# A change to a kernel

A Trainium2 kernel in raw Bass. Each change is traced through the code before it is run; then its result is given, and at the end why.

## The inputs

From the reference program:

~~~python
D_MODEL = 1024
BATCH = 1
SEQ = 256
DEPTH = 1
CHUNK = 64
N_MEM = 256
EPS = 1e-6
ROPE_THETA = 10000.0
RET_HEADS = 4
RET_DK = 64
RET_DV = 128
SWA_HEADS = 4
SWA_KV_HEADS = 2
SWA_DH = 64
SWA_WINDOW = 128
SWA_WIN_CHUNKS = SWA_WINDOW // CHUNK
MEM_HEADS = 4
MEM_DH = 64
N_EXPERTS = 32
TOP_K = 4
D_EXPERT = D_MODEL
SWIGLU_LIMIT = 7.0
SWIGLU_ALPHA = 1.702
MOE_BLOCK = 256
RET_QK_W = RET_HEADS * RET_DK
RET_V_W = RET_HEADS * RET_DV
SWA_Q_W = SWA_HEADS * SWA_DH
SWA_KV_W = SWA_KV_HEADS * SWA_DH
MEM_Q_W = MEM_HEADS * MEM_DH
MEM_KV_W = 2 * MEM_HEADS * MEM_DH
MIX_WIDTH = RET_V_W + SWA_Q_W + MEM_Q_W
IN_SPLITS = (RET_QK_W, RET_QK_W, RET_V_W, RET_V_W, SWA_Q_W, SWA_KV_W, SWA_KV_W, MEM_Q_W)
IN_WIDTH = RET_QK_W * 2 + RET_V_W * 2 + SWA_Q_W + SWA_KV_W * 2 + MEM_Q_W
kernel_name = "hybrid_retention_swa_memory_moe_block"
_drawn_inputs = setup_inputs
def setup_inputs(seed: int = 0) -> dict:
    key = jax.random.key(seed)
    ks = jax.random.split(key, 24)
    f32 = jnp.float32
    nrm = lambda k, shape, s: jax.random.normal(k, shape, f32) * s
    gain = lambda k, shape: 1.0 + 0.02 * jax.random.normal(k, shape, f32)
    x = jax.random.normal(ks[0], (BATCH, SEQ, D_MODEL), f32)
    mem = jax.random.normal(ks[1], (BATCH, N_MEM, D_MODEL), f32)
    offsets = jax.random.randint(ks[2], (BATCH, 1), 0, 64, dtype=jnp.int32) * CHUNK
    positions = (offsets + jnp.arange(SEQ, dtype=jnp.int32)[None, :]).astype(jnp.int32)
    return {
        "x": x,
        "mem": mem,
        "positions": positions,
        "g_mix": gain(ks[3], (DEPTH, D_MODEL)),
        "g_mem": gain(ks[4], (DEPTH, D_MODEL)),
        "w_in": nrm(ks[5], (DEPTH, D_MODEL, IN_WIDTH), D_MODEL ** -0.5),
        "w_mem_kv": nrm(ks[6], (DEPTH, D_MODEL, MEM_KV_W), D_MODEL ** -0.5),
        "swa_q_gain": gain(ks[7], (DEPTH, SWA_DH)),
        "swa_k_gain": gain(ks[8], (DEPTH, SWA_DH)),
        "swa_sinks": nrm(ks[9], (DEPTH, SWA_HEADS), 0.5),
        "mem_q_gain": gain(ks[10], (DEPTH, MEM_DH)),
        "mem_k_gain": gain(ks[11], (DEPTH, MEM_DH)),
        "w_out": nrm(ks[12], (DEPTH, MIX_WIDTH, D_MODEL), MIX_WIDTH ** -0.5),
        "g_ffn": gain(ks[13], (DEPTH, D_MODEL)),
        "w_router": nrm(ks[14], (DEPTH, D_MODEL, N_EXPERTS), D_MODEL ** -0.5),
        "b_router": nrm(ks[15], (DEPTH, N_EXPERTS), 0.01),
        "w_up": nrm(ks[16], (DEPTH, N_EXPERTS, D_MODEL, 2 * D_EXPERT), D_MODEL ** -0.5),
        "b_up": nrm(ks[17], (DEPTH, N_EXPERTS, 2 * D_EXPERT), 0.01),
        "w_down": nrm(ks[18], (DEPTH, N_EXPERTS, D_EXPERT, D_MODEL), D_EXPERT ** -0.5),
        "b_down": nrm(ks[19], (DEPTH, N_EXPERTS, D_MODEL), 0.01),
    }
def setup_inputs(seed=0):
    import zlib
    import numpy as np
    out = dict(_drawn_inputs(seed))
    spreads = {}
    factors = {'g_mem': 7.977,
     'swa_q_gain': 19.191,
     'swa_k_gain': 27.685,
     'swa_sinks': 8.0,
     'mem_q_gain': 6.196,
     'mem_k_gain': 5.577,
     'b_up': 36.727,
     'b_down': 42.49,
     'g_ffn': 4.505,
     'b_router': 7.242}
    for name, (base, spread) in spreads.items():
        noise = np.random.default_rng([zlib.crc32(name.encode()), seed]).standard_normal(out[name].shape)
        drawn = base * np.exp(spread * noise) if base else spread * noise
        out[name] = __import__('jax').numpy.asarray(drawn.astype(out[name].dtype))
    for name, factor in factors.items():
        out[name] = (out[name] * factor).astype(out[name].dtype)
    return out
~~~

## The kernel

This version passes the check below. Parts that the changes do not touch are left out, as marked.

~~~python
from contextlib import ExitStack
import numpy as np
import concourse.bass as bass
from concourse import mybir
P = 128
CHUNK = 64
EPS = 1e-6
ROPE_THETA = 10000.0
RET_HEADS, RET_DV = 4, 128
SWA_HEADS, SWA_KV_HEADS = 4, 2
MEM_HEADS = 4
DH = 64
# ... lines 13 to 19 left out
SLOTS = 64
RING = 12
# ... lines 22 to 35 left out
CONST_COLS = 0
# ... lines 37 to 39 left out
KEPT_CONSTS, EARLY_CONSTS = CONST_AT["row"][1], CONST_AT["before"][1]
# ... lines 41 to 46 left out
def shape_constants(n_experts):
# ... lines 48 to 68 left out
    pair = np.arange(18) % (n_experts // 2)
    put("row", p[:, None] % n_experts - 2.0 * pair[None, :])
    return c
def layer_kernel(nc, x, mem, x_turned, mem_turned, positions, w_mq, w_in, w_mem_kv, small_params, w_out_rows, w_router, w_moe, b_up,
                 b_down, constants, out):
    _, S, D = x.shape
    E = w_router.shape[2]
    F = b_up.shape[2] // 2
    TILES = S // P
    KD = D // P
    KF = F // P
    PAIRS = E // 2
    BLOCKS = S // SLOTS
    N = 512
# ... lines 83 to 86 left out
    H2_BANKS, H2_LAST = (2, 7, 5, 6), 3
    ROUTE_BANKS = (2, 5)
    FIRST_GATHER_BANKS, GATHER_BANKS = (6, 7), (1, 3)
    DOWN_BANKS, TURN_BANKS, BACK_BANK = (0, 2), (0, 1), 2
    RESULT_BANKS = (4, 5, 6, 7)
    assert (S, D, F, E) == (256, 1024, 1024, P // 4) and mem.shape[1] == S
    MIX_CHUNKS = 8
    UP_CHUNKS = KD
    DOWN_CHUNKS = KF // 2
    PAIR_CHUNKS = UP_CHUNKS + DOWN_CHUNKS
    TWOS = PAIR_CHUNKS // 2
# ... lines 98 to 102 left out
    with ExitStack() as ctx:
        def sb(name, shape, dt=F32):
            return ctx.enter_context(nc.sbuf_tensor(name, shape, dt))
        def sem(name):
            return ctx.enter_context(nc.semaphore(name))
        psum = ctx.enter_context(nc.psum_tensor("psum", [P, 8, N], F32))
# ... lines 109 to 126 left out
        xy = carve(TILES * D).rearrange("p (t d) -> p t d", t=TILES)
        const = carve(KEPT_CONSTS)
        bup_rows = carve(N)
        gatesT = tiles(carve(TILES * P))
# ... lines 131 to 133 left out
        rs_ffn = carve(TILES)
        sel_and_gated = carve(2 * TILES * P)
        sel, gated = (tiles(a) for a in (sel_and_gated[:, 0:TILES * P], sel_and_gated[:, TILES * P:]))
        back = tiles(carve(TILES * P))
        expert_start = at[0]
        XT_cols, actT_cols, Y, sig = carve(KD * P), carve(KF * P), carve(D), carve(N)
# ... lines 140 to 154 left out
        logits, chosen, spared, powers, spots = (tiles(router[:, i * TILES * E:(i + 1) * TILES * E]) for i in range(5))
        iota_one = router[:, TILES * E * 5:]
        ones, before, small, late_const = borrowed(Y, P, P, 224, CONST_COLS - EARLY_CONSTS)
# ... lines 158 to 189 left out
        slots = [ring[:, s, :] for s in range(RING)]
        two_slots = [ring[:, s:s + 2, :].rearrange("p s c -> p (s c)") for s in range(0, RING, 2)]
# ... lines 192 to 217 left out
        ident = constant("ident")
# ... lines 219 to 227 left out
        two_in = [sem(f"two_in{d}") for d in range(TWOS)]
        fifth_in, seventh_in, ninth_in, tenth_half_in = (
            sem("fifth_in"), sem("seventh_in"), sem("ninth_in"), sem("tenth_half_in"))
        quarters_in = [sem(f"quarter_in{i}") for i in range(4)]
        half_used = sem("half_used")
        slot_used = sem("slot_used")
# ... lines 234 to 257 left out
            sem("cat_mem"), sem("cat_swa"), sem("ret_gated"), sem("ret_turned"), sem("cat_ret"))
        x2_half, h2_half, h2T_half, xt_first = sem("x2_half"), sem("h2_half"), sem("h2T_half"), sem("xt_first")
        mixed, x2_ready = sem("mixed"), sem("x2_ready")
        h2_turned, h2T_ready, routed, top_ready, top_exp = (
            sem("h2_turned"), sem("h2T_ready"), sem("routed"), sem("top_ready"), sem("top_exp"))
# ... lines 263 to 268 stand in the diff
        sig_ready, act_ready = sem("sig_ready"), sem("act_ready")
        up_done = sem("up_done")
        up_read = sem("up_read")
        gatesT_ready, bdown_used = sem("gatesT_ready"), sem("bdown_used")
        gated_turned, back_ready = sem("gated_turned"), sem("back_ready")
        act_turned, actT_ready = sem("act_turned"), sem("actT_ready")
        down_half, y_ready, combined, y_added = sem("down_half"), sem("y_ready"), sem("combined"), sem("y_added")
        def pair_used(q):
            return q * PAIR_CHUNKS + (MIX_CHUNKS + PAIR_CHUNKS)
        block = ctx.enter_context(nc.Block())
        def overflowing(eng):
            eng.wait_ge(count_ready, 1)
            return eng.value_load(count_i[0:1, 0:1], min_val=0, max_val=S) > SLOTS
        def further_blocks(eng, pair):
            with eng.Fori(0, BLOCKS - 1) as b:
                with eng.Fori(0, PAIRS) as p:
                    pair(b * PAIRS + p, p)
# ... lines 286 to 288 left out
        def _(sp):
            for i, (k0, k1) in enumerate(zip(FIRST_PIECES, FIRST_PIECES[1:])):
                if i > 0:
                    sp.dma_start(hT_and_gains[:, x_piece(i)], x_turned[:, x_piece(i)]).then_inc(xT_in[i], 16)
                part = slice((KD - k1) * N, (KD - k0) * N)
                sp.dma_start(w_group[3][:, part], w_in[3, :, part]).then_inc(swa_w_in[i], 16)
            for t in range(TILES):
                sp.dma_start(xy[:, t], x[0, t * P:(t + 1) * P, :]).then_inc(x_in[t], 16)
            sp.dma_start(pos_i, positions).then_inc(pos_in, 16)
            sp.dma_start(param, small_params).then_inc(params_in, 16)
            sp.dma_start(slots[0][:, 0:2048], w_mq).then_inc(w_mq_in, 16)
# ... lines 300 to 304 left out
            sp.dma_start(before, constants[:, KEPT_CONSTS:EARLY_CONSTS]).then_inc(const_in, 16)
# ... lines 306 to 309 left out
            def two_chunks(idx):
                return w_moe[bass.ds(idx, 1)].rearrange("o r c -> (o r) c")
            def chunk(n):
                return w_moe[n // 2, :, n % 2 * SLOT_COLS:(n % 2 + 1) * SLOT_COLS]
            def first_chunk(j):
                sp.dma_start(slots[j], chunk(j)).then_inc(two_in[j // 2], 16)
# ... lines 316 to 337 left out
            sp.wait_ge(routed, TILES)
            first_chunk(11)
            def wait_used(q, j):
                sp.wait_ge(slot_used, q * PAIR_CHUNKS + (MIX_CHUNKS - PAIR_CHUNKS + j + 1))
            def credit(d):
                for arrived in ((), (), (fifth_in,), (seventh_in,), (ninth_in,), (tenth_half_in, *quarters_in))[d]:
                    sp.sem_inc(arrived, 16)
            def second_pair():
                for j in range(HALVED):
                    for i in range(2):
# ... lines 348 to 352 left out
                        sp.dma_start(slots[j][:, part], chunk(PAIR_CHUNKS + j)[:, part]).then_inc(two_in[j // 2], 16)
                for j in range(HALVED, SINGLES):
                    wait_used(1, j)
                    sp.dma_start(slots[j], chunk(PAIR_CHUNKS + j)).then_inc(two_in[j // 2], 16)
                for d in range(SINGLES // 2, TWOS):
                    wait_used(1, 2 * d + 1)
                    sp.dma_start(two_slots[d], two_chunks(TWOS + d)).then_inc(two_in[d], 16)
                for d in range(TWOS):
                    credit(d)
            def pair(q, p):
                for d in range(TWOS):
# ... lines 364 to 369 stand in the diff
                    wait_used(q, 2 * d + 1)
                    sp.dma_start(two_slots[d], two_chunks(q * TWOS + d)).then_inc(two_in[d], 16)
                for d, arrived in ((2, ((two_in[2],), (fifth_in,))), (3, ((two_in[3],), (seventh_in,))),
                                   (4, ((two_in[4],), (ninth_in,))), (5, ((two_in[5], tenth_half_in), quarters_in))):
                    for i in range(2):
                        wait_used(q, 2 * d + i)
                        src = chunk(q * PAIR_CHUNKS + 2 * d + i)
                        size = SLOT_COLS // len(arrived[i])
                        for k, done in enumerate(arrived[i]):
                            part = slice(k * size, (k + 1) * size)
                            sp.dma_start(slots[2 * d + i][:, part], src[:, part]).then_inc(done, 16)
            def store_result():
                for n in range(2):
                    for t in range(TILES):
                        sp.wait_ge(y_added, 2 * n + t + 1)
# ... lines 385 to 392 stand in the diff
                store_result()
            with sp.Else():
                store_result()
            sp.wait_ge(out_written, 16 * 4)
        @block.gpsimd
        def _(pool):
            count = [0]
            def step(ins):
                count[0] += 1
                ins.then_inc(pool_step, 1)
                pool.wait_ge(pool_step, count[0])
            nc.gpsimd.memset(ones, 1.0).then_inc(ones_ready, 1)
            step(nc.gpsimd.memset(minus_half, -0.5))
            def root(name, summed, done, ss, rs, width):
                n = ss.shape[1]
                pool.wait_ge(summed, done)
                step(nc.gpsimd.tensor_scalar(ss, ss, 1.0 / width, EPS, ALU.mult, ALU.add))
# ... lines 410 to 417 left out
            for t in range(TILES):
                pool.wait_ge(squares["ffn"], t + 1)
                step(nc.gpsimd.tensor_scalar(ss_half[:, t:t + 1], ss_half[:, t:t + 1], 1.0 / D, EPS, ALU.mult, ALU.add))
            for t in range(TILES):
                pool.wait_ge(squares["ffn"], t + 3)
                step(nc.gpsimd.tensor_scalar(ss_ffn[:, t:t + 1], ss_half[:, 2 + t:3 + t], 1.0 / D, ss_half[:, t:t + 1],
                                             ALU.mult, ALU.add))
                nc.gpsimd.tensor_tensor(rs_ffn[:, t:t + 1], ss_ffn[:, t:t + 1], minus_half[:, 0:1], ALU.pow
                                        ).then_inc(rstd["ffn"], 1)
        @block.scalar
        def _(act):
            act.dma_start(hT_and_gains[:, x_piece(0)], x_turned[:, x_piece(0)]).then_inc(xT_in[0], 16)
            def row_squares(name, src, ss, arrived, other):
                for t in range(TILES):
                    act.wait_ge(arrived[t], 16)
# ... lines 433 to 436 left out
            row_squares("x", xy, ss_x, x_in, tmpB)
# ... lines 438 to 483 left out
            for h in range(MEM_HEADS):
                act.wait_ge(mem_max_ready, h + 1)
                for t in range(TILES):
                    c = 2 * h + t
                    nc.scalar.activation(memP[:, h, t], psum[:, HEAD_BANKS[h], t * 256:(t + 1) * 256], ACT.Exp, scale=SCALE,
                                         bias=mem_neg[:, c:c + 1], accum_out=mem_sum[:, c:c + 1]).then_inc(mem_exp, 1)
# ... lines 490 to 496 left out
            for h in range(SWA_HEADS):
                act.wait_ge(swa_max_ready, h + 1)
                for t, (lo, hi) in enumerate(((0, P), (P, 3 * P))):
                    c = 2 * h + t
                    nc.scalar.activation(swaP[:, h, lo:hi], swaP[:, h, lo:hi], ACT.Exp, bias=swa_neg[:, c:c + 1],
                                         accum_out=swa_sum[:, c:c + 1]).then_inc(swa_exp, 1)
                    nc.scalar.activation(swa_sink[:, c:c + 1], parameter("sinks")[:, h:h + 1], ACT.Exp,
                                         bias=swa_neg[:, c:c + 1]).then_inc(swa_exp, 1)
# ... lines 505 to 509 left out
            for t in range(TILES):
                act.wait_ge(ret_read, t + 1)
                nc.scalar.activation(tmpA[:, t * N:(t + 1) * N], psum[:, RET_O_BANKS[t]], ACT.Square
# ... lines 513 to 519 left out
            for n in range(4):
                act.dma_start(bup_rows[n * E:(n + 1) * E, :], b_up[0, :, n * N:(n + 1) * N]).then_inc(bup_in, 16)
# ... lines 522 to 524 left out
            for t in range(TILES):
                act.wait_ge(ret_turned, t + 1)
                nc.scalar.activation(catT[:, 0:4, t * P:(t + 1) * P], psum[:, 5 + t].rearrange("p (h n) -> p h n", h=4),
                                     ACT.Copy).then_inc(cat_ret, 1)
            def square_half(c):
                n, t = c // 2, c % 2
# ... lines 531 to 537 stand in the diff
            square_half(1)
            for t in range(TILES):
                square_half(2 + t)
                act.wait_ge(top_ready, t + 1)
                nc.scalar.activation(powers[:, t], logits[:, t], ACT.Exp, bias=top_neg[:, t:t + 1])
                nc.scalar.activation(top_g[:, t], top_v[:, t, 0:TOP_K], ACT.Exp, bias=top_neg[:, t:t + 1],
                                     accum_out=top_sum[:, t:t + 1]).then_inc(top_exp, 1)
# ... lines 545 to 551 stand in the diff
                    if i == 0:
# ... lines 553 to 560 stand in the diff
                                         psum[:, TURN_BANKS[i]].rearrange("p (k s) -> p k s", k=4), ACT.Copy
                                         ).then_inc(actT_ready, 1)
# ... lines 563 to 575 stand in the diff
        @block.vector
        def _(dve):
            V = nc.vector
            count = [0]
            def step(ins):
                count[0] += 1
                ins.then_inc(dve_step, 1)
                dve.wait_ge(dve_step, count[0])
            def turned_gain(dst, src, gain0, k0, kn, n):
                g = norm_gain[:, gain0 + k0:gain0 + k0 + kn].unsqueeze(2).to_broadcast([P, kn, n])
                return V.tensor_tensor(dst, src.rearrange("p (k n) -> p k n", k=kn), g, ALU.mult)
            for i, k in enumerate(reversed(range(KD))):
                if i in FIRST_PIECES:
                    dve.wait_ge(xT_in[FIRST_PIECES.index(i)], 16)
                V.tensor_scalar(hT[:, k], hT[:, k], norm_gain[:, k:k + 1], None, ALU.mult).then_inc(hT_ready, 1)
            dve.wait_ge(pos_in, 16)
            dve.wait_ge(const_in, 16 * 3)
            step(V.tensor_copy(posf, pos_i))
            for t in range(TILES):
                step(V.tensor_scalar(angle[:, 0, t], constant("inv"), posf[:, t:t + 1], None, ALU.mult))
            step(V.tensor_scalar(turns[:, 0], angle[:, 0], float(1 / (2 * np.pi)), ROUND, ALU.mult, ALU.add))
            step(V.tensor_scalar(turns[:, 1], angle[:, 0], float(1 / (2 * np.pi)), 0.25, ALU.mult, ALU.add))
            step(V.tensor_scalar(turns[:, 1], turns[:, 1], ROUND, None, ALU.add))
            step(V.tensor_scalar(turns[:], turns[:], ROUND, None, ALU.subtract))
            step(V.tensor_copy(angle[:, 1], angle[:, 0]))
            for part in (TWO_PI_HI, TWO_PI_MID, TWO_PI_LO):
                step(V.scalar_tensor_tensor(out=angle[:, 0:2], in0=turns[:], scalar=-part, in1=angle[:, 0:2],
                                            op0=ALU.mult, op1=ALU.add))
            step(V.tensor_scalar(angle[:, 1], angle[:, 1], float(np.pi / 2), None, ALU.add))
# ... lines 605 to 608 left out
            V.tensor_scalar(sin2[:, :, 0:32], angle[:, 2], -1.0, None, ALU.mult)
# ... lines 610 to 612 left out
            step(V.tensor_copy(swa_gain[:, 4:6], parameter("swa_k").unsqueeze(1).to_broadcast([P, 2, DH])))
            dve.wait_ge(rstd["x"], 1)
            for t in range(TILES):
                V.tensor_scalar(cosr[:, t], cos2[:, t], rs_x[:, t:t + 1], None, ALU.mult)
                last = V.tensor_scalar(sinr[:, t], sin2[:, t], rs_x[:, t:t + 1], None, ALU.mult)
            last.then_inc(rotation_ready, 1)
# ... lines 619 to 624 left out
            def head_sums(name, src, ss, done, n):
                dve.wait_ge(squares[name], done)
                V.tensor_reduce(ss, heads(src, n), AX_X, ALU.add).then_inc(sums[name], 1)
# ... lines 628 to 643 left out
            def rotate(dst, src, swapped, cos, sin, n):
                src, dst, swapped = heads(src, n), heads(dst, n), heads(swapped, n)
                for lo, hi in ((0, 32), (32, 64)):
                    last = V.tensor_tensor(swapped[:, :, lo:hi], src[:, :, 32 - lo:64 - lo],
# ... lines 648 to 669 left out
            def gate(t):
                dve.wait_ge(rg_sig, t + 1)
                V.scalar_tensor_tensor(out=rg[:, t], in0=psum[:, 3 + t], scalar=rs_x[:, t:t + 1], in1=rg[:, t],
                                       op0=ALU.mult, op1=ALU.mult).then_inc(rg_ready, 1)
# ... lines 674 to 688 left out
            for h in range(SWA_HEADS):
# ... lines 690 to 695 left out
                V.tensor_scalar(swa_neg[:, 2 * h:2 * h + 2], swa_max[:, 2 * h:2 * h + 2],
                                parameter("sinks")[:, h:h + 1], -1.0, ALU.max, ALU.mult).then_inc(swa_max_ready, 1)
            dve.wait_ge(decay_ready, RET_HEADS)
            for h in range(RET_HEADS):
# ... lines 700 to 702 left out
                V.scalar_tensor_tensor(out=retP[:, h], in0=psum[:, RET_BANKS[h], 0:3 * P], scalar=SCALE,
                                       in1=decay[:, h], op0=ALU.mult, op1=ALU.mult).then_inc(retP_ready, 1)
            for h in range(SWA_HEADS):
# ... lines 706 to 708 left out
                step(V.reciprocal(swa_inv[:, 2 * h:2 * h + 2], swa_inv[:, 2 * h:2 * h + 2]))
                for t, (lo, hi) in enumerate(((0, P), (P, 3 * P))):
                    V.tensor_scalar(swaP[:, h, lo:hi], swaP[:, h, lo:hi], swa_inv[:, 2 * h + t:2 * h + t + 1], None,
                                    ALU.mult).then_inc(swaP_ready, 1)
            for t in range(TILES):
                head_sums("ret", tmpA[:, t * N:(t + 1) * N], ss_ret[:, 4 * t:4 * t + 4], t + 1, 4)
            for t in range(TILES):
                dve.wait_ge(rstd["ret"], t + 1)
                o = tmpB[:, t * N:(t + 1) * N]
                step(V.tensor_tensor(heads(o, 4), heads(psum[:, RET_O_BANKS[t]], 4),
                                     per_head(rs_ret[:, 4 * t:4 * t + 4], 4, RET_DV), ALU.mult))
                V.tensor_tensor(o, o, rg[:, t], ALU.mult).then_inc(ret_gated, 1)
            def add_mixed(c):
                n, t = c // 2, c % 2
                dve.wait_ge(mixed, c + 1)
                parts = ((0, N, x2_ready),) if c < 3 else ((0, N // 2, x2_half), (N // 2, N, x2_ready))
                for lo, hi, ready in parts:
                    part = xy[:, t, n * N + lo:n * N + hi]
                    V.tensor_tensor(part, psum[:, MIXED_BANKS[c], lo:hi], part, ALU.add).then_inc(ready, 1)
            def take_h2(c):
                i, t = c // 2, c % 2
                if c == 3:
# ... lines 731 to 734 left out
                    turned_gain(hT[:, 6:8, t * P:(t + 1) * P], psum[:, H2_LAST, 0:2 * P], 2 * KD, 6, 2, P
# ... lines 736 to 740 left out
            def choose(t):
                dve.wait_ge(routed, t + 1)
                dve.wait_ge(rstd["ffn"], t + 1)
                step(V.scalar_tensor_tensor(out=logits[:, t], in0=psum[:, ROUTE_BANKS[t], 0:E], scalar=rs_ffn[:, t:t + 1],
                                            in1=parameter("b_router"), op0=ALU.mult, op1=ALU.add))
                step(V.max(top_v[:, t], logits[:, t]))
                step(V.memset(top_v[:, t, TOP_K:], GONE))
                step(V.match_replace(spared[:, t], top_v[:, t], logits[:, t], -GONE))
                V.tensor_scalar(chosen[:, t], spared[:, t], -GONE, None, ALU.is_equal).then_inc(chosen_ready, 1)
                V.tensor_scalar(top_neg[:, t:t + 1], top_v[:, t, 0:1], -1.0, None, ALU.mult).then_inc(top_ready, 1)
            def weigh(t):
                dve.wait_ge(top_exp, t + 1)
                step(V.reciprocal(top_inv[:, t:t + 1], top_sum[:, t:t + 1]))
                V.scalar_tensor_tensor(out=gates[:, t], in0=powers[:, t], scalar=top_inv[:, t:t + 1], in1=chosen[:, t],
                                       op0=ALU.mult, op1=ALU.mult).then_inc(gates_ready, 1)
            def build_whose(p):
# ... lines 757 to 762 stand in the diff
            add_mixed(1)
            take_h2(0)
            take_h2(1)
# ... lines 766 to 784 stand in the diff
                        last = V.tensor_scalar(sel[:, t, e * SLOTS:(e + 1) * SLOTS], constant("iota"),
                                               place[:, t, bass.ds(2 * q + e, 1)], rs_ffn[:, t:t + 1],
                                               ALU.is_equal, ALU.mult)
                last.then_inc(sel_ready, 1)
            def build_gated(q, p):
                for t in range(TILES):
                    for e in range(2):
                        last = V.tensor_scalar(gated[:, t, e * SLOTS:(e + 1) * SLOTS], constant("iota"),
                                               place[:, t, bass.ds(2 * q + e, 1)], gates[:, t, bass.ds(2 * p + e, 1)],
                                               ALU.is_equal, ALU.mult)
                last.then_inc(gated_ready, 1)
            def take_gathered(q, i, banks=GATHER_BANKS):
                dve.wait_ge(gathered, 2 * q + (i + 1))
                turned_gain(XT[:, 4 * i:4 * i + 4], psum[:, banks[i]], 2 * KD, 4 * i, 4, P).then_inc(xt_ready, 1)
            for b in range(BLOCKS):
                last = V.tensor_scalar(place[:, :, b * E:(b + 1) * E], spots, -1.0 - b * SLOTS, None, ALU.add)
            step(last)
            weigh(1)
            dve.wait_ge(gathered, 1)
            turned_gain(XT[:, 0:2], psum[:, 6, 0:2 * P], 2 * KD, 0, 2, P).then_inc(xt_first, 1)
            turned_gain(XT[:, 2:4], psum[:, 6, 2 * P:4 * P], 2 * KD, 2, 2, P).then_inc(xt_ready, 1)
            dve.wait_ge(counted, 1)
            step(V.tensor_reduce(count_f, psum[:, 4, 256:256 + E], AX_X, ALU.max))
            V.tensor_copy(count_i, count_f[0:1]).then_inc(count_ready, 1)
            take_gathered(0, 1, FIRST_GATHER_BANKS)
            def pair(q, p, first=False):
                if not first:
                    for i in range(2):
                        take_gathered(q, i)
                build_sel(q + 1)
                if not first:
                    dve.wait_ge(back_ready, q)
                build_gated(q, p)
                for i in range(2):
                    dve.wait_ge(up_done, 4 * q + (2 * i + 1))
                    V.tensor_scalar(glu, psum[:, i], LIMIT, None, ALU.min).then_inc(glu_ready, 1)
                    dve.wait_ge(up_done, 4 * q + (2 * i + 2))
                    V.tensor_scalar(lin, psum[:, 2 + i], LIMIT, -LIMIT, ALU.min, ALU.max).then_inc(up_read, 1)
                    dve.wait_ge(up_read, 2 * q + (i + 1))
                    V.scalar_tensor_tensor(out=lin, in0=lin, scalar=1.0, in1=glu, op0=ALU.add, op1=ALU.mult
                                           ).then_inc(lin1_ready, 1)
                    dve.wait_ge(lin1_ready, 2 * q + (i + 1))
                    dve.wait_ge(sig_ready, 2 * q + (i + 1))
                    V.tensor_tensor(sig, lin, sig, ALU.mult).then_inc(act_ready, 1)
                    if i == 0:
                        dve.wait_ge(act_ready, 2 * q + 1)
                        dve.wait_ge(biased, q + 1)
                        build_whose(p + 1)
            def add_result(done):
                for c in range(4):
                    n, t = c // 2, c % 2
                    dve.wait_ge(combined, done - 3 + c)
                    part = xy[:, t, n * N:(n + 1) * N]
                    V.tensor_tensor(part, psum[:, RESULT_BANKS[c]], part, ALU.add).then_inc(y_added, 1)
# ... lines 839 to 847 left out
        def _(pe):
# ... lines 849 to 874 left out
            def project(n, t, b, done, steps=range(KD), used=0):
# ... lines 876 to 881 left out
                if k == KD - 1:
                    mm.then_inc(done, 1)
# ... lines 884 to 887 left out
            def turn_heads(src, b, groups, done):
# ... lines 889 to 892 left out
                mm.then_inc(done, 1)
# ... lines 894 to 973 left out
            for g in range(2):
                pe.wait_ge(swaPT_ready, 2 * g + 2)
                for c, (t, b) in enumerate(((0, 0), (1, 0), (1, 1))):
                    for r in range(2):
                        h = 2 * g + r
                        first = g * 256 + t * P
                        mm = pe.matmul(psum[r * DH:(r + 1) * DH, 4, first:first + P], sv[:, b, g * DH:(g + 1) * DH],
                                       swaPT[:, h, c * P:(c + 1) * P], start=b == 0, stop=b == t)
            mm.then_inc(swa_read, 1)
            def mix(c, steps):
                n, t = c // 2, c % 2
                for i in steps:
                    k = (6, 7, 4, 5, 0, 1, 2, 3)[i]
                    if i == 4 and n == 0:
                        pe.wait_ge(cat_ret, t + 1)
                    mm = pe.matmul(psum[:, MIXED_BANKS[c]], catT[:, k, t * P:(t + 1) * P],
                                   w_out_sb[n][:, k], start=i == 0, stop=i == KD - 1)
                if i == KD - 1:
                    mm.then_inc(mixed, 1)
            def turn_h2(c):
# ... lines 994 to 998 left out
                for k in range(4):
                    first = (4 * i + k) * P
                    bank, col = (H2_LAST, k - 2) if c == 3 and k >= 2 else (H2_BANKS[c], k)
                    if c == 3 and k == 2:
                        pe.wait_ge(x2_ready, c + 1)
                    mm = turn(psum[:, bank, col * P:(col + 1) * P], xy[:, t, first:first + P])
                    if k == 0 and c in (1, 3):
                        mm.then_inc(slot_used, 1)
# ... lines 1007 to 1024 stand in the diff
            pe.wait_ge(cat_mem, 1)
            mix(0, range(2))
            for t in range(TILES):
                pe.wait_ge(ret_gated, t + 1)
                for h in range(RET_HEADS):
                    c = t * N + h * P
# ... lines 1031 to 1034 left out
            mix(0, range(2, 8))
            mix(1, range(8))
            pe.wait_ge(w_out_in[1], 16)
            turn_h2(0)
            mix(2, range(2))
            turn_h2(1)
            mix(2, range(2, 8))
            mix(3, range(2))
# ... lines 1043 to 1052 stand in the diff
                    mm = pe.matmul(psum[:, n], whose[rows, :], bup_rows[rows, :], start=start, stop=False,
                                   skip_group_check=True)
                return mm
            def gather(q, ks=range(KD), banks=GATHER_BANKS):
                pe.wait_ge(sel_ready, q + 1)
                for k in ks:
                    c = (k % 4) * P
                    for t in range(TILES):
                        mm = pe.matmul(psum[:, banks[k // 4], c:c + P], xy[:, t, k * P:(k + 1) * P], sel[:, t],
# ... lines 1062 to 1077 stand in the diff
                pe.wait_ge(count_ready, 1)
                pe.wait_ge(gates_ready, TILES)
# ... lines 1080 to 1100 stand in the diff
                    mm = turn(psum[:, TURN_BANKS[i], k * P:(k + 1) * P], sig[:, k * P:(k + 1) * P])
                mm.then_inc(act_turned, 1)
            def wait_chunk(q, j, first):
                if first:
                    if j % 2 == 0:
                        pe.wait_ge(two_in[j // 2], 32)
                    return
                arrived = (*(two_in[j // 2] if j % 2 == 0 else None for j in range(5)), fifth_in, two_in[3], seventh_in,
# ... lines 1109 to 1132 stand in the diff
                        bias(p, (1, 3)).then_inc(biased, 1)
                    elif j == half + 2:
                        pe.wait_ge(gated_ready, q + 1)
                        pe.wait_ge(up_read, 2 * q + 1)
                        turn(psum[:, BACK_BANK, 0:P], gated[:, 0])
                        turn(psum[:, BACK_BANK, P:2 * P], gated[:, 1]).then_inc(gated_turned, 1)
                    elif j == UP_CHUNKS - 1:
                        turn_act(q, 0)
                    wait_chunk(q, j, first)
                    weights = [slots[j][:, k * 2 * F:(k + 1) * 2 * F] for k in range(2)]
                    last = j % half == half - 1
                    for i in range(2):
                        k = 2 * (j % half) + i
                        for part in range(2):
                            bank = j // half + 2 * part
                            for e in range(2):
                                r = e * SLOTS
                                column = e * 2 * N + part * N
                                mm = pe.matmul(psum[r:r + SLOTS, bank], XT[:, k, r:r + SLOTS],
                                               weights[i][:, column:column + N], start=k == 0 and not first,
                                               stop=k == KD - 1, skip_group_check=True)
                                if j == half and i + part + e == 0:
                                    mm.then_inc(slot_used, 1)
                            if last and i == 1:
# ... lines 1157 to 1167 stand in the diff
                    last = i == DOWN_CHUNKS - 1
                    slot = slots[UP_CHUNKS + i]
                    wait_chunk(q, UP_CHUNKS + i, first)
                    for k in range(2):
                        if not first and i == DOWN_CHUNKS - 2 and k == 1:
                            pe.wait_ge(tenth_half_in, q * 16)
                        for n in range(2):
                            if not first and last:
                                pe.wait_ge(quarters_in[2 * k + n], q * 16)
                            for e in range(2):
                                r = e * SLOTS
                                column = ((2 * k + n) * 2 + e) * N
                                mm = pe.matmul(psum[r:r + SLOTS, DOWN_BANKS[n]], actT[:, 2 * i + k, r:r + SLOTS],
                                               slot[:, column:column + N],
                                               start=i == 0 and k == 0, stop=last and k == 1)
                                if i + k + n + e == 0:
                                    mm.then_inc(slot_used, 1)
# ... lines 1185 to 1197 stand in the diff
                further_blocks(pe, lambda r, p: pair(r + PAIRS, p, own=True))
def by_rows(w):
    k, n = w.shape[0] // P, w.shape[1]
    return w.reshape(k, P, n).transpose(1, 0, 2).reshape(P, k * n)
def up_chunks(w):
# ... lines 1203 to 1242 left out
~~~

## The check

Each version is built for the chip and then run in the instruction-level simulator with its race detector on. The run must end, and the outputs must be finite and agree with the reference within bounds. A version can fail by a data race, a semaphore race, a deadlock, NaN or inf, wrong values, a read of memory that it has not written, or a refusal by the build. The simulator fills memory that was never written with NaN and refuses most reads of bytes that still belong to an earlier tile.

## Change 1, to the kernel above

~~~diff
--- before.py
+++ after.py
@@ -263,6 +263,7 @@
         chosen_ready, gates_ready, placed, count_ready = (
             sem("chosen_ready"), sem("gates_ready"), sem("placed"), sem("count_ready"))
         gates_turned, counted = sem("gates_turned"), sem("counted")
+        sel_first = sem("sel_first")
         sel_ready, gated_ready, whose_ready = sem("sel_ready"), sem("gated_ready"), sem("whose_ready")
         biased, gathered, xt_ready = sem("biased"), sem("gathered"), sem("xt_ready")
         glu_ready, lin1_ready = sem("glu_ready"), sem("lin1_ready")
@@ -364,6 +365,17 @@
                     wait_used(q, 2 * d + 1)
                     sp.dma_start(two_slots[d], two_chunks(p * TWOS + d)).then_inc(two_in[d], 16)
                     credit(d)
+            def pair_before_last():
+                q = PAIRS - 2
+                for d in range(TWOS - 1):
+                    wait_used(q, 2 * d + 1)
+                    sp.dma_start(two_slots[d], two_chunks(q * TWOS + d)).then_inc(two_in[d], 16)
+                    credit(d)
+                for j, done in ((PAIR_CHUNKS - 2, two_in[TWOS - 1]), (PAIR_CHUNKS - 1, quarters_in[0])):
+                    wait_used(q, j)
+                    sp.dma_start(slots[j], chunk(q * PAIR_CHUNKS + j)).then_inc(done, 16)
+                for arrived in (tenth_half_in, *quarters_in[1:]):
+                    sp.sem_inc(arrived, 16)
             def last_pair():
                 q = PAIRS - 1
                 for d in range(2):
@@ -385,8 +397,9 @@
                         sp.dma_start(out[0, t * P:(t + 1) * P, n * N:(n + 1) * N], xy[:, t, n * N:(n + 1) * N]
                                      ).then_inc(out_written, 16)
             second_pair()
-            with sp.Fori(2, PAIRS - 1) as q:
+            with sp.Fori(2, PAIRS - 2) as q:
                 pair(q, q)
+            pair_before_last()
             last_pair()
             with sp.If(overflowing(sp)):
                 further_blocks(sp, lambda r, p: pair(r + PAIRS, p))
@@ -531,7 +544,7 @@
                 act.wait_ge(x2_ready, c + 1)
                 if n == 1:
                     act.wait_ge(squares["ffn"], t + 1)
-                spare = (sig, sel_and_gated)[t]
+                spare = XT_cols[:, t * N:(t + 1) * N]
                 nc.scalar.activation(spare, xy[:, t, n * N:(n + 1) * N], ACT.Square, accum_out=ss_half[:, c:c + 1]
                                      ).then_inc(squares["ffn"], 1)
             square_half(0)
@@ -545,7 +558,7 @@
             act.wait_ge(gates_turned, 1)
             nc.scalar.activation(gatesT[0:E], psum[0:E, 4, 0:256].rearrange("p (t n) -> p t n", t=TILES), ACT.Copy
                                  ).then_inc(gatesT_ready, 1)
-            def pair(q, first=False):
+            def pair(q, bdown=False):
                 for i in range(2):
                     act.wait_ge(glu_ready, 2 * q + (i + 1))
                     nc.scalar.activation(sig, glu, ACT.Sigmoid, scale=ALPHA).then_inc(sig_ready, 1)
@@ -553,8 +566,8 @@
                         act.wait_ge(gated_turned, q + 1)
                         nc.scalar.activation(back, psum[:, BACK_BANK, 0:256].rearrange("p (t n) -> p t n", t=TILES), ACT.Copy
                                              ).then_inc(back_ready, 1)
-                    elif first:
-                        act.wait_ge(act_ready, 2)
+                    elif bdown:
+                        act.wait_ge(act_ready, 2 * q + 2)
                         act.dma_start(Y[0:E, :], b_down[0]).then_inc(bdown_in, 16)
                     act.wait_ge(act_turned, 2 * q + (i + 1))
                     nc.scalar.activation(actT[:, 4 * i:4 * i + 4],
@@ -563,13 +576,14 @@
                 for n in range(2):
                     if n == 0:
                         act.wait_ge(down_half, q + 1)
-                        if first:
+                        if bdown:
                             act.wait_ge(bdown_used, 1)
                     else:
                         act.wait_ge(slot_used, pair_used(q))
                     nc.scalar.activation(Y[:, n * N:(n + 1) * N], psum[:, DOWN_BANKS[n]], ACT.Copy).then_inc(y_ready, 1)
-            pair(0, first=True)
-            with act.Fori(1, PAIRS) as q:
+            pair(0)
+            pair(1, bdown=True)
+            with act.Fori(2, PAIRS) as q:
                 pair(q)
             with act.If(overflowing(act)):
                 further_blocks(act, lambda r, p: pair(r + PAIRS))
@@ -757,6 +771,14 @@
                 V.tensor_scalar(whose.rearrange("p (e s) -> p e s", e=2),
                                 constant("half").unsqueeze(2).to_broadcast([P, 2, SLOTS]), constant("row")[:, bass.ds(p, 1)], None,
                                 ALU.is_equal).then_inc(whose_ready, 1)
+            def place_and_select(t):
+                dve.wait_ge(placed, t + 1)
+                step(V.scalar_tensor_tensor(out=spots[:, t], in0=psum[:, ROUTE_BANKS[t], 64:64 + E], scalar=1.0,
+                                            in1=chosen[:, t], op0=ALU.add, op1=ALU.mult))
+                for e in range(2):
+                    last = V.tensor_scalar(sel[:, t, e * SLOTS:(e + 1) * SLOTS], iota_one, spots[:, t, e:e + 1],
+                                           rs_ffn[:, t:t + 1], ALU.is_equal, ALU.mult)
+                last.then_inc((sel_first, sel_ready)[t], 1)
             V.tensor_scalar(iota_one, constant("iota"), 1.0, None, ALU.add)
             build_whose(0)
             add_mixed(0)
@@ -766,19 +788,13 @@
             add_mixed(2)
             take_h2(2)
             choose(0)
+            place_and_select(0)
             add_mixed(3)
             take_h2(3)
             weigh(0)
             V.memset(place[:, :, BLOCKS * E:], -FAR)
             choose(1)
-            dve.wait_ge(placed, 1)
-            step(V.scalar_tensor_tensor(out=spots, in0=psum[:, 5, 64:128].rearrange("p (t e) -> p t e", t=TILES),
-                                        scalar=1.0, in1=chosen, op0=ALU.add, op1=ALU.mult))
-            for t in range(TILES):
-                for e in range(2):
-                    last = V.tensor_scalar(sel[:, t, e * SLOTS:(e + 1) * SLOTS], iota_one, spots[:, t, e:e + 1],
-                                           rs_ffn[:, t:t + 1], ALU.is_equal, ALU.mult)
-            last.then_inc(sel_ready, 1)
+            place_and_select(1)
             def build_sel(q):
                 for t in range(TILES):
                     for e in range(2):
@@ -1007,18 +1023,23 @@
                     elif c == 3 and k == 1:
                         mm.then_inc(h2_half, 1)
                 mm.then_inc(h2_turned, 1)
-            def route(t):
-                for k in range(KD):
+            def route(t, steps=range(KD)):
+                for k in steps:
                     if t == 1 and k == 4:
                         pe.wait_ge(h2T_half, 1)
                     elif k % 4 == 0 or (t == 1 and k == 6):
                         pe.wait_ge(h2T_ready, 2 * (k // 4) + t + 1)
                     mm = pe.matmul(psum[:, ROUTE_BANKS[t], 0:E], hT[:, k, t * P:(t + 1) * P], wr[:, k],
                                    start=k == 0, stop=k == KD - 1)
-                mm.then_inc(routed, 1)
-            def keep_warm(n, bank):
-                for _ in range(n):
-                    pe.matmul(psum[:, bank, 0:P], ident, ones, start=True, stop=True)
+                if k == KD - 1:
+                    mm.then_inc(routed, 1)
+            def count(t):
+                pe.wait_ge(chosen_ready, t + 1)
+                here = psum[:, ROUTE_BANKS[t], 64:64 + E]
+                mm = pe.matmul(here, before, chosen[:, t], start=True, stop=t == 0)
+                if t == 1:
+                    mm = pe.matmul(here, ones, chosen[:, 0], start=False, stop=True)
+                mm.then_inc(placed, 1)
             pe.wait_ge(ones_ready, 1)
             pe.wait_ge(swaPT_ready, 4)
             pe.wait_ge(w_out_in[0], 16)
@@ -1043,10 +1064,12 @@
             turn_h2(2)
             mix(3, range(2, 5))
             route(0)
-            mix(3, range(5, 8))
-            keep_warm(3, H2_LAST)
+            mix(3, range(5, 7))
+            count(0)
+            mix(3, range(7, 8))
+            route(1, range(2))
             turn_h2(3)
-            route(1)
+            route(1, range(2, KD))
             def bias(p, banks, start=False):
                 for n in banks:
                     rows = slice(n * E, (n + 1) * E)
@@ -1062,16 +1085,20 @@
                                        start=t == 0, stop=t == TILES - 1)
                     if k % 4 == 3:
                         mm.then_inc(gathered, 1)
+            def gather_first(t, ks):
+                pe.wait_ge((sel_first, sel_ready)[t], 1)
+                for k in ks:
+                    c = (k % 4) * P
+                    mm = pe.matmul(psum[:, FIRST_GATHER_BANKS[k // 4], c:c + P], xy[:, t, k * P:(k + 1) * P], sel[:, t],
+                                   start=t == 0 and k == ks[0], stop=t == 1, skip_group_check=True)
+                if t == 1:
+                    mm.then_inc(gathered, 1)
+            gather_first(0, range(KD // 2))
+            count(1)
             pe.wait_ge(bup_in, 16 * 4)
             pe.wait_ge(whose_ready, 1)
-            bias(0, (0, 1), start=True)
-            keep_warm(3, H2_LAST)
-            pe.wait_ge(chosen_ready, 2)
-            pe.matmul(psum[:, 5, 64:128], before, chosen.rearrange("p t e -> p (t e)"), start=True, stop=False)
-            pe.matmul(psum[:, 5, 96:128], ones, chosen[:, 0], start=False, stop=True).then_inc(placed, 1)
-            bias(0, (2, 3), start=True).then_inc(biased, 1)
-            keep_warm(4, 7)
-            gather(0, range(KD // 2), FIRST_GATHER_BANKS)
+            bias(0, (0, 2), start=True)
+            gather_first(1, range(KD // 2))
             pe.matmul(psum[:, 4, 256:256 + E], ones, chosen[:, 0], start=True, stop=False)
             pe.matmul(psum[:, 4, 256:256 + E], ones, chosen[:, 1], start=False, stop=True).then_inc(counted, 1)
             def turn_gates():
@@ -1080,21 +1107,22 @@
                 for t in range(TILES):
                     mm = turn(psum[0:E, 4, t * P:(t + 1) * P], gates[:, t])
                 mm.then_inc(gates_turned, 1)
-            def combine(q):
+            def combine(q, cs=range(4), start=False):
                 pe.wait_ge(back_ready, q + 1)
-                for c in range(4):
+                for c in cs:
                     n, t = c // 2, c % 2
                     pe.wait_ge(y_ready, 2 * q + (n + 1))
-                    pe.matmul(psum[:, RESULT_BANKS[c]], back[:, t], Y[:, n * N:(n + 1) * N], start=False, stop=False,
+                    pe.matmul(psum[:, RESULT_BANKS[c]], back[:, t], Y[:, n * N:(n + 1) * N], start=start, stop=False,
                               skip_group_check=True).then_inc(combined, 1)
-            def combine_bdown():
+            def combine_bdown(cs):
                 pe.wait_ge(gatesT_ready, 1)
                 pe.wait_ge(bdown_in, 16)
-                for c in range(4):
+                for c in cs:
                     n, t = c // 2, c % 2
-                    mm = pe.matmul(psum[:, RESULT_BANKS[c]], gatesT[0:E, t], Y[0:E, n * N:(n + 1) * N], start=True, stop=False,
+                    mm = pe.matmul(psum[:, RESULT_BANKS[c]], gatesT[0:E, t], Y[0:E, n * N:(n + 1) * N], start=False, stop=False,
                                    skip_group_check=True)
-                mm.then_inc(bdown_used, 1)
+                if c == 3:
+                    mm.then_inc(bdown_used, 1)
             def turn_act(q, i):
                 pe.wait_ge(act_ready, 2 * q + (i + 1))
                 for k in range(4):
@@ -1109,24 +1137,31 @@
                            two_in[4], ninth_in, two_in[5], None)[j]
                 if arrived is not None:
                     pe.wait_ge(arrived, q * 16 + 16 * (TWO_LOADS[j // 2] - 1 if j % 2 == 0 else 0))
-            def pair(q, p, first=False, own=False):
-                if not first:
-                    pe.wait_ge(up_read, 2 * q)
-                    gather(q)
-                    if not own:
-                        combine(q - 1)
+            def pair(q, p, first=False, second=False, own=False):
                 half = UP_CHUNKS // 2
                 for j in range(UP_CHUNKS):
                     if first and j == 0:
                         pe.wait_ge(xt_first, 1)
-                    elif j == first:
+                    elif not first and j == 0:
+                        pe.wait_ge(up_read, 2 * q)
+                        gather(q, range(KD // 2))
+                        if not own:
+                            combine(q - 1, (0,), start=second)
+                        pe.wait_ge(y_ready, 2 * q)
                         pe.wait_ge(xt_ready, 2 * q + 1)
-                    elif j == half // 2:
+                    elif first and j == 1:
+                        pe.wait_ge(xt_ready, 1)
+                    elif j == 1:
+                        gather(q, range(KD // 2, KD))
+                        if not own:
+                            combine(q - 1, (1,), start=second)
+                    elif j == 2:
+                        if not first and not own:
+                            combine(q - 1, (2, 3), start=second)
                         pe.wait_ge(xt_ready, 2 * q + 2)
-                    if first and j == 1:
-                        gather(0, range(KD // 2, KD), FIRST_GATHER_BANKS)
-                        turn_gates()
-                    if j == half - 1 and not first:
+                    if j == half - 1 and first:
+                        bias(0, (1, 3), start=True).then_inc(biased, 1)
+                    elif j == half - 1:
                         pe.wait_ge(whose_ready, q + 1)
                         bias(p, (0, 2))
                     elif j == half + 1 and not first:
@@ -1157,11 +1192,15 @@
                                 mm.then_inc(up_done, 1)
                         if first and i == 0 and j < HALVED:
                             mm.then_inc(half_used, 1)
+                        if first and i == 0 and j == 1:
+                            gather_first(0, range(KD // 2, KD))
+                            gather_first(1, range(KD // 2, KD))
+                            turn_gates()
                     if not last:
                         mm.then_inc(slot_used, 1)
                 pe.wait_ge(back_ready, q + 1)
                 for i in range(DOWN_CHUNKS):
-                    if i == 2:
+                    if i == 1:
                         turn_act(q, 1)
                     if i % 2 == 0:
                         pe.wait_ge(actT_ready, 2 * q + (i // 2 + 1))
@@ -1185,13 +1224,14 @@
                             if last and k == 1 and n == 0:
                                 mm.then_inc(down_half, 1)
                     mm.then_inc(slot_used, 1)
-                if first:
-                    combine_bdown()
+                    if second and i >= 2:
+                        combine_bdown((0, 1) if i == 2 else (2, 3))
                 if own:
                     combine(q)
             pair(0, 0, first=True)
+            pair(1, 1, second=True)
             overflow = overflowing(pe)
-            with pe.Fori(1, PAIRS) as q:
+            with pe.Fori(2, PAIRS) as q:
                 pair(q, q)
             combine(PAIRS - 1)
             with pe.If(overflow):
~~~

### Trace

1. Hunks in order:
   - A new semaphore `sel_first`.
   - SP: `pair_before_last` for q=14, touching slots 0..11, `two_in`, `quarters_in` and `tenth_half_in`. The SP loop becomes 2..13.
   - ACT: the square scratch moves from `sig`/`sel_and_gated` to `XT_cols`. The b_down load into `Y` moves to pair 1.
   - DVE: `place_and_select(t)` reads banks 2 and 5, columns 64:96, and writes `spots[:, t]` and `sel[:, t]`.
   - PE: split `route`, new `count(t)`, no `keep_warm`. `gather_first` uses banks 6/7, and bias goes (0,2) then (1,3).
   - PE: `combine` takes pieces with `start=second`. `combine_bdown` runs in pair 1 with start=False. `turn_act(q,1)` moves to i==1. Pair 1 is unrolled.

2. Is there a cycle around `count(0)`? DVE runs `choose(0)`, then waits placed>=1, and only then runs `add_mixed(3)`. PE runs `route(0)`, mix(3) steps 5,6, `count(0)` (waits chosen_ready>=1), the last mix(3) step, `route(1, range(2))` and `turn_h2(3)`. `choose(0)` needs routed 1 and rstd["ffn"] 1. The latter needs squares 3, from `square_half(2)`, which needs x2_ready 3 from `add_mixed(2)`. None of these needs mixed 4. The loop is open.

3. Banks of `count`. Bank 2 holds the logits of t=0. `choose(0)` reads them in a step completed before chosen_ready, so start=True in columns 64:96 clears only finished bits. Bank 5 receives `route(1)` steps 0,1. PE already waited h2T_ready 3 in `route(0)`, so turned h2 of c=2 has left bank 5. `turn_h2(3)` writes banks 6 and 3, so no start lands in bank 5 before steps 2..7 accumulate. `count(1)` waits chosen_ready 2. It opens with `before`, and `ones` adds at start=False: the same sum as before.

4. DVE operands: `spots[:, t]` is [P,32] from one PSUM input and one SBUF input, which is legal. `chosen[:, t]` is visible because placed follows PE's wait on chosen_ready. `spots` is stepped before `sel` reads it, and rs_ffn[t] was awaited in `choose(t)`.

5. `gather_first(0, range(4))` starts only at k=0, clearing bank 6. Columns k=1..3 find clear bits and overwrite, then t=1 adds, as the Trainium skill's PSUM page describes for several groups in one bank. No other start touches bank 6 between. Has bank 6 been drained? `route(1)` waits h2T_half and h2T_ready 4, so yes. The t=1 call waits sel_ready 1 and gives gathered 1. Later k=4..7 does the same in bank 7, giving gathered 2, which `take_gathered(0,1)` awaits. `build_sel(1)` comes after that wait, so `sel` is not overwritten early.

6. Bias, pair 0. Banks 0,2 get start=True before j=0. Bank 2's last DVE read precedes sel_first, which PE waited for. Banks 1,3 get start=True at j=3, before j=4 writes them. Up matmuls use start=False when first. `whose` is rebuilt only after biased 1. At j=1 `turn_gates` needs count_ready and gates_ready 2. Both come from DVE work whose last waits on PE are gathered 1 and counted 1, already issued.

7. Middle pair, q=5. j=0 waits up_read 10, gathers into bank 1 (gathered 11), combines c=0, then waits y_ready 10 and xt_ready 11. y_ready 10 drains DOWN_BANKS 0,2 before up matmuls write them. j=1 gathers into bank 3 while PE reads XT[0:4]. DVE writes XT[4:8], disjoint, and xt_ready 12 is awaited at j=2. Banks 1,3 are written at j=4, after both reads. `back` is overwritten only after gated_turned at j=6, behind combine's last piece at j=2.

8. Result banks. Pair 1 runs combine(0) with start=True per bank 4..7. Bank 4's gate copy by ACT precedes y_ready 1 on ACT's strict FIFO queue, and its count read precedes count_ready. Banks 6,7 were read before xt_ready 2. In pair 1 `combine_bdown` adds at i=2 and i=3 onto set bits. Each bank has one opening matmul; the sum is complete.

9. `Y`. ACT loads b_down in pair 1 after act_ready 4. That follows up_done 8, which PE fires at j=7, behind combine(0) at j=2. Thus earlier Y reads and writes are ordered. ACT then waits bdown_used 1 before overwriting Y. PE gives it at i=3 without awaiting ACT's new Y, so no cycle. In pair 0, Y covers `ones`/`before` only after up_done 1, later than their last matmuls.

10. `turn_act(q,1)` at i=1 writes bank 1; the down groups sit in banks 0,2. act_ready 2q+2 means bank 1 has been read. actT[4:8] is awaited at i=2 as before.

11. SP, q=14. quarters_in[0] stands at 13*16=208 and the whole slot 11 load makes 224. PE waits quarters_in[0]>=224 first, at k=0,n=0, so the manual 16s on the other three expose nothing. tenth_half_in reaches 224; slot 10 is guarded by two_in[5], awaited at its start. `wait_used(14,11)` means PE passed its q=13 waits, and q=15 loads again wait on slot use. No increment can satisfy another pair's wait. Sources n=178,179 match two-chunk row 89.

12. `XT_cols` scratch. t*N gives columns 0:512 and 512:1024. Reuse by c=2,3 waits squares t+1. DVE's first XT write waits gathered 1, behind sel_ready, rstd 2 and squares 4. Whether an earlier buffer shares XT_cols stands in left-out lines and is not guessed. `sel` loses its ACT scratch use, so early `sel[:, 0]` writes meet no ACT write.

13. No failure follows from the printed lines. The riskiest new access is the b_down load over `Y` in pair 1, closed by `act.wait_ge(act_ready, 2 * q + 2)`. The residual doubt is aliasing of `XT_cols`. The forecast is a pass.

Verdict before the run: it passes the check (chance of passing: 77 in 100).

### Result

The version passed the check. It also gave the right result on a Trainium2 chip.

## Why change 1 passed

A near version failed with a data race:

~~~text
PsumBankConflict: PSUM bank conflict (core 0): PE WRITE(psum) and the earlier Activation READ(psum) both use PSUM bank 2, partitions 0-31, and nothing orders them: the earlier instruction is Activation instruction #96 and engine PE is only synchronized with Activation instructions through #95.
Prior Instruction I-590 : ACT Activation wait:S[slot_used]>=20 out=[dt.float32@everything_set+55986:[[57048, 128], [1, 512]]] in=[dt.float32@psum_set+1024:[[4096, 128], [1, 512]], 0, 1, 0] func=ActivationFunctionType.Copy  update:S[y_ready]++1
[cut]
~~~

From that version to this one:

~~~diff
--- before.py
+++ after.py
@@ -1091,5 +1091,5 @@
                     c = (k % 4) * P
                     mm = pe.matmul(psum[:, FIRST_GATHER_BANKS[k // 4], c:c + P], xy[:, t, k * P:(k + 1) * P], sel[:, t],
-                                   start=t == 0, stop=t == 1, skip_group_check=True)
+                                   start=t == 0 and k == ks[0], stop=t == 1, skip_group_check=True)
                 if t == 1:
                     mm.then_inc(gathered, 1)
@@ -1148,4 +1148,5 @@
                         if not own:
                             combine(q - 1, (0,), start=second)
+                        pe.wait_ge(y_ready, 2 * q)
                         pe.wait_ge(xt_ready, 2 * q + 1)
                     elif first and j == 1:
~~~

The most fragile place is the split `combine`. Before the change, all of `combine(q - 1)` ran ahead of the up matmuls, so its c=2 piece waited for `y_ready` 2q. Now only c=0 runs at j=0, and it waits for 2(q-1)+1 = 2q-1. That covers ACT's copy out of bank 0, not its copy out of bank 2, yet `bank = j // half + 2 * part` sends up matmuls into bank 2 at j=0.

`pe.wait_ge(y_ready, 2 * q)` closes this. The near version lacked it. Its message names ACT's read of bank 2 after `slot_used`>=20, which is `pair_used(0)`, so it is pair 0's n=1 copy, and PE was synchronized only through the preceding ACT instruction. The PE write is likely pair 1's j=0, part-1 matmul; the message gives no PE id.

The near version also had `start=t == 0` for every k in `gather_first`. All of t=0 runs before t=1, and the Trainium skill's PSUM page says each start clears the whole bank's bits. The t=1 pass would then overwrite the t=0 partial sums of the first three 128-column blocks in a bank. `k == ks[0]` leaves one start per bank. No run isolates this fault; the race was reported first.

The trace in hindsight. The forecast was right. Step 7 decided it: with q=5, c=0 waits for `y_ready` 9 and the added wait requires 10, before any up matmul writes banks 0 and 2. Step 5 closed the start-flag risk correctly. 

Step 13 called the b_down load the riskiest access. That load is ordered as step 9 says, but the near run puts the exposed place at bank 2. Step 8 leaves bank 5 unchecked; its last DVE read precedes `sel_ready`.

Step 12 left `XT_cols` aliasing open because the carving lines are left out. The simulator pass found no conflict there, and the chip gave the right result. Step 3 also leans on the left-out body of `take_h2`.

To carry over. When a block of matmuls that carried semaphore waits is split and partly moved later, recount which wait still stands before the first write to each PSUM bank. When a loop nest is reordered so that several groups are open in one bank × quadrant, check that only the first matmul there has start set.
